# A change to a kernel

A Trainium2 kernel in raw Bass. Each change is traced through the code before it is run; then its result is given, and at the end why.

## The inputs

From the reference program:

~~~python
D_MODEL = 1024
BATCH = 1
SEQ = 512
DEPTH = 2
GRID_W = 64
CHUNK = 128
EPS = 1e-6
MIX_WIDTH = D_MODEL
RET_HEADS = 8
RET_DH = (MIX_WIDTH // 2) // RET_HEADS
RET_WIDTH = RET_HEADS * RET_DH
ROPE_BASE = 10000.0
NA_HEADS = 8
NA_DH = (MIX_WIDTH // 2) // NA_HEADS
NA_WIDTH = NA_HEADS * NA_DH
NA_WIN_R = 8
NA_WIN_C = 16
NA_QBLK = 16
AB_IN_DIM = 4 * RET_WIDTH + 3 * NA_WIDTH
SSD_INNER = 2 * D_MODEL
SSD_HEADDIM = 64
SSD_HEADS = SSD_INNER // SSD_HEADDIM
SSD_GROUPS = 4
SSD_HPG = SSD_HEADS // SSD_GROUPS
SSD_STATE = 128
SSD_CONV = 5
SSD_XBC = SSD_INNER + 2 * SSD_GROUPS * SSD_STATE
SSD_IN_DIM = SSD_INNER + SSD_XBC + 2 * SSD_HEADS
FFN_DIM = 2816
FFN_CONV = 3
N_EVEN = (DEPTH + 1) // 2
N_ODD = DEPTH // 2
CHUNK_2 = 64
N_MIXERS = 4
N_A = len(range(0, DEPTH, N_MIXERS))
N_B = len(range(1, DEPTH, N_MIXERS))
N_C = len(range(2, DEPTH, N_MIXERS))
N_D = len(range(3, DEPTH, N_MIXERS))
Q_BLOCK = 128
MLA_HEADS = 16
MLA_NOPE = 64
MLA_ROPE = 32
MLA_V = 64
def setup_inputs(seed=0):
    out = dict(first_inputs(seed))
    for name, value in second_inputs(seed + 1).items():
        if name != "x":
            out[name + "_2"] = value
    return out
def setup_inputs(seed=0):
    import zlib
    import numpy as np
    out = dict(_drawn_inputs(seed))
    spreads = {}
    factors = {'c_conv_b': 2.952,
     'norm_mix_2': 6.07,
     'norm_ffn_2': 3.682,
     'mla_q_norm_2': 8.0,
     'mla_kv_norm_2': 8.0,
     'mla_q_gain_2': 8.0,
     'mla_k_gain_2': 8.0,
     'mlstm_head_norm_2': 8.0}
    for name, (base, spread) in spreads.items():
        noise = np.random.default_rng([zlib.crc32(name.encode()), seed]).standard_normal(out[name].shape)
        drawn = base * np.exp(spread * noise) if base else spread * noise
        out[name] = __import__('jax').numpy.asarray(drawn.astype(out[name].dtype))
    for name, factor in factors.items():
        out[name] = (out[name] * factor).astype(out[name].dtype)
    return out
~~~

## The kernel

This version passes the check below. Parts that the changes do not touch are left out, as marked.

~~~python
import math
from contextlib import ExitStack
import numpy as np
import concourse.bass as bass
from concourse import mybir
F32 = mybir.dt.float32
F32R = mybir.dt.float32r
ALU = mybir.AluOpType
ACT = mybir.ActivationFunctionType
AX = mybir.AxisListType
P = 128
SEQ = 512
# ... lines 13 to 19 left out
NA_HEADS = 8
GRID_W = 64
ROWS = SEQ // GRID_W
WIN_R, WIN_C, QBLK = 8, 16, 16
# ... lines 24 to 26 left out
MLA_HEADS, MLA_QK, MLA_NOPE, MLA_ROPE = 16, 96, 64, 32
Q_RANK, KV_RANK = 384, 256
# ... lines 29 to 38 left out
STREAM = [("ab_in", 28), ("ab_out", 8), ("up0", 44), ("down0", 22), ("c_in", 41), ("c_out", 16),
          ("up1", 44), ("down1", 22), ("mla_d", 6), ("mla_q", 6), ("mla_kv", 4),
          ("mla_o", 8), ("mlp_up0", 32), ("mlp_down0", 32), ("ml_in", 25), ("ml_out", 8),
          ("mlp_up1", 32), ("mlp_down1", 32)]
FIRST = {}
_at = 0
for _name, _n in STREAM:
    FIRST[_name] = _at
# ... lines 47 to 53 left out
_at = 0
for _name, _n in COLS:
    COL[_name] = _at
    _at += _n
NCOLS = _at
# ... lines 59 to 79 stand in the diff
        cos, sin = np.cos(ang).T.astype(f), np.sin(ang).T.astype(f)
        c, s = np.zeros((P, SEQ), f), np.zeros((P, SEQ), f)
        for r in range(rows):
            c[base_row + r], s[base_row + r] = cos[r % half], sin[r % half]
        return c, s
# ... lines 85 to 90 stand in the diff
        k0 = min(max(c0 - WIN_C // 2, 0), GRID_W - SPAN)
        kcol = k0 + (np.arange(256) // ROWS)[None, :]
        start = np.clip(c0 + qcol - WIN_C // 2, 0, GRID_W - WIN_C)
        masks.append(np.where((kcol >= start) & (kcol < start + WIN_C), 0.0, NEG))
    mmask = np.zeros((P, SEQ))
    mmask[:64, SEQ - 64:] = NEG
    t = {"ident": np.eye(P), "ones": np.ones((P, P)),
         "blk64": (p // HD == np.arange(P)[None, :] // HD) / HD,
# ... lines 99 to 105 stand in the diff
    def __init__(self, base, r=None, step=4):
        self.base, self.r, self.step = base, r, step
    def __add__(self, k):
        return At(self.base + k, self.r, self.step)
    def half(self):
# ... lines 111 to 113 left out
    def value(self, mult=1, plus=0):
        b = self.base * mult + plus
        return b if self.r is None else self.r * (self.step * mult) + b
def tiles(eng, lo, hi, group=4):
    trips = (hi - lo) // group
    if trips >= 2:
        with eng.Fori(0, trips) as r:
            for c in range(group):
                yield At(lo + c, r, group)
        lo += trips * group
    for m in range(lo, hi):
        yield At(m)
def build(nc, A, stop=None):
    with ExitStack() as ctx:
        sems = {}
        def sem(name):
            if name not in sems:
                sems[name] = ctx.enter_context(nc.semaphore(name))
            return sems[name]
# ... lines 133 to 159 left out
        over_a, _ = place("over_a", 4 * SEQ, at=a_at)
# ... lines 161 to 165 left out
        bank = [ctx.enter_context(nc.psum_tensor(f"bank{i}", [P, SEQ], F32)) for i in range(8)]
        def tile(m, lo=0, hi=P):
# ... lines 168 to 183 left out
        def table_map(kind, at):
            out = {}
            for n, w in TABLES[kind]:
# ... lines 187 to 196 left out
        MLA_T = table_map("mla", 38 * SEQ)
        CONSTS = {EPS: 0, MLA_QK * EPS: 1, 4 * EPS: 28}
        def const(v, lo=0, hi=P):
# ... lines 200 to 212 left out
            slot = i.base % 4
            sp.dma_start(wraw[:, slot * BLOCK:(slot + 1) * BLOCK],
                         A["w"][bass.ds(i.value(), 1), :, :] if i.r is not None else A["w"][i.base:i.base + 1])\
                .then_inc(sem(f"w_loaded{slot}"), 16)
# ... lines 217 to 238 stand in the diff
                sp_pairs(sp, f)
                rest = FIRST[f"mlp_down{f}"] + 4
                for i in tiles(sp, rest, NBLOCKS if f else first_pair(1) + 2):
                    sp.wait_ge(sem("w_used"), i.value(1, extra(rest) - 3))
                    sp_load(sp, i)
        def sp_rotary(sp, n):
# ... lines 245 to 247 left out
            out, src = rot_swap(n), tile(ROTARY[n])
            for lo in range(0, P, 32):
                a = lo + 32 if lo // 32 % 2 == 0 else lo - 32
                sp.dma_start(out[lo:lo + 32, :], src[a:a + 32, :]).then_inc(sem(f"moved{n % 2}"), 16)
        def sp_shift(sp):
            sp.wait_ge(sem("v_turned"), 4)
            for lo, x in ((0, 0), (HD, 1)):
# ... lines 255 to 260 stand in the diff
                ssd_load(sp, 5)
            ssd_load(sp, 2 * j + 6)
            ssd_load(sp, 2 * j + 7)
        def act_split(act, i):
# ... lines 265 to 315 left out
        UP_OF = ["ab_in", "up0", "c_in", "up1", "mla_d", "mlp_up0", "ml_in", "mlp_up1"]
        NORM_G = [("mix_pre", 0), ("ffn_pre", 0), ("mix_pre", 8), ("ffn_pre", 8),
                  ("mix2", 0), ("ffn2", 0), ("mix2", 8), ("ffn2", 8)]
        POSTED = (1, 2, 3, 4)
        def act_rsqrt(act, src, dst, scale, eps, done, lo=0, hi=P, power=-0.5):
            act_order(act, act.activation(dst, src, ACT.Ln, bias=const(eps, lo, hi), scale=scale))
            act.activation(dst, dst, ACT.Exp, scale=power).then_inc(sem(done), 1)
        X_PIECES = (0, 2, 4)
        def act_norm(act, n):
            g, g0 = NORM_G[n]
            for m in range(KT):
                if n == 0:
                    if m == 0:
                        act.wait_ge(sem("moved0"), 32)
                    elif m in X_PIECES:
                        act.wait_ge(sem(f"moved{X_PIECES.index(m)}"), 16)
# ... lines 332 to 335 left out
                    act.wait_ge(sem("x_ready"), 8 * (n - 1) + m + 1)
# ... lines 337 to 355 left out
        def dve_norm_sum(dve, n, lo, hi):
            for m in range(lo, hi):
                dve.wait_ge(sem("norm_sq"), 8 * n + m + 1)
                ins = dve.tensor_tensor(mt(0), mt(0), mt(m), ALU.add)
# ... lines 360 to 398 left out
        AHEAD = {"up0": ffn_block, "up1": ffn_block, "c_in": early_block}
# ... lines 400 to 407 left out
        def dve_scaled(dve, name, m, norm, out, done, scale=None, view=None, hi=P):
# ... lines 409 to 411 left out
            src, by = bank[m.base % 4][0:hi, :], rstd[0:hi, :]
            if view:
                src, by = src.rearrange(view, r=ROWS), by.rearrange(view, r=ROWS)
            if scale is None:
                dve.tensor_tensor(out, src, by, ALU.mult).then_inc(sem(done), 1)
            else:
                dve.scalar_tensor_tensor(out=out, in0=src, scalar=scale, in1=by, op0=ALU.mult, op1=ALU.mult)\
                    .then_inc(sem(done), 1)
        def pe_up(pe, name, norm, segments, between=None):
            b0 = FIRST[name]
            first = 3 if norm in POSTED else 2
            pe_up_first(pe, b0, norm, (0, 0, 1) if norm in POSTED else (0, 3) if norm else (0, 2))
            if between:
                for m in range(first):
                    between(pe, m)
            for lo, hi, read, more in segments:
# ... lines 428 to 430 left out
                for m in tiles(pe, max(lo, first), hi):
# ... lines 432 to 435 left out
                    for k in range(KT):
                        mm = three(pe, bank[m.base % 4][:, :], w_parts(i, k * P), hn_parts(k), k == 0, k == KT - 1)
                        if m.r is None and m.base == first and k == (1 if norm in POSTED else 3):
# ... lines 439 to 494 left out
        def dve_columns(dve, src, n):
            dve.wait_ge(sem("column_turned"), n)
            dve_order(dve, dve.tensor_copy(stats[:, 4:4 + NT], src))
        def dve_tokens(dve, name, lo, out, banked, done):
            for t in range(NT):
# ... lines 500 to 503 left out
                dve.tensor_scalar(out(t), bank[(lo + t) % 4][:, :], stats[:, 4 + t:5 + t], None, ALU.mult)\
                    .then_inc(sem(done), 1)
        def wait_up(eng, name, m):
            eng.wait_ge(sem("w_used"), m.value(1, FIRST[name] + 1 + extra(FIRST[name])))
        def act_high(act, name, k):
            src, ready, _ = MIXERS[name]
# ... lines 510 to 513 left out
            act.activation(ahi[:, c:c + SEQ], src(k), ACT.Copy).then_inc(sem("a_hi"), 1)
# ... lines 515 to 520 left out
        def act_down(act, name, K, begun):
            b0 = FIRST[name]
            for lo, hi in ((0, 4), (4, K - 2), (K - 2, K)):
                for k in tiles(act, lo, hi):
# ... lines 525 to 528 left out
        def dve_down(dve, name, K, begun):
            b0 = FIRST[name]
            for lo, hi in ((0, 4), (4, K - 2), (K - 2, K)):
                for k in tiles(dve, lo, hi):
# ... lines 533 to 540 left out
        def pe_down(pe, name, K, d, free):
# ... lines 542 to 548 left out
            for lo, hi in ((2, last),) if name in FIRST_ROWS else ((0, 1), (1, last)):
                for k in tiles(pe, lo, hi):
# ... lines 551 to 628 left out
        def dve_post(dve, name, K, d, g, g0):
# ... lines 630 to 642 left out
            for i, c in enumerate(HALVES):
# ... lines 644 to 647 left out
                dve.tensor_tensor(x, x, y, ALU.add).then_inc(sem("x_ready" if i else "post_unit"), 1)
# ... lines 649 to 653 left out
            dve.tensor_tensor(xt(1), xt(1), mt(1), ALU.add).then_inc(sem("x_ready"), 1)
            for m in range(2, KT + 2):
                if m == 3:
                    dve.wait_ge(sem("post_unit"), 10 * d + 5)
                    dve.tensor_tensor(xt(2), xt(2), mt(2), ALU.add).then_inc(sem("x_ready"), 1)
# ... lines 659 to 662 left out
        def pool_post(pool, d):
            pool.wait_ge(sem("x_ready"), 8 * d + 3)
            for m in range(3, KT):
                pool.wait_ge(sem("post_unit"), 10 * d + m + 3)
                pool.tensor_tensor(xt(m), xt(m), mt(m), ALU.add).then_inc(sem("x_ready"), 1)
        def dve_add(dve, name, K, d):
            for m in range(KT + 1):
                if m < KT:
                    wait_down(dve, name, K, d, m)
                    dve.tensor_tensor(xt(m), xt(m), bank[m][:, :], ALU.add).then_inc(sem("x_ready"), 1)
# ... lines 673 to 689 left out
        def act_ffn_up(act, f):
            b0 = FIRST[f"up{f}"]
            for lo, hi in ((0, 4), (4, 40), (40, 44)):
                for m in tiles(act, lo, hi):
# ... lines 694 to 699 left out
                    if m.base >= 4:
                        act.wait_ge(sem("ffn_hidden"), m.half().value(1, 22 * f - 1))
# ... lines 702 to 706 left out
        def dve_ffn_up(dve, f):
            b0 = FIRST[f"up{f}"]
            for lo, hi in ((0, 4), (4, 40), (40, 44)):
                for m in tiles(dve, lo, hi):
# ... lines 711 to 723 left out
                    dve.scalar_tensor_tensor(out=c[:, 1:SEQ], in0=u[:, 0:SEQ - 1], scalar=col("fw", m + 132 * f),
                                             in1=c[:, 1:SEQ], op0=ALU.mult, op1=ALU.add).then_inc(sem("ffn_left"), 1)
                    dve.wait_ge(sem("ffn_left"), m.value(1, 44 * f + 1))
                    dve.scalar_tensor_tensor(out=c[:, 0:SEQ - 1], in0=u[:, 1:SEQ], scalar=col("fw", m + (132 * f + 88)),
                                             in1=c[:, 0:SEQ - 1], op0=ALU.mult, op1=ALU.add).then_inc(sem("ffn_conv"), 1)
# ... lines 729 to 745 left out
        def first_pair(f):
            return FIRST[f"mlp_up{f}"] + PLAIN
# ... lines 748 to 757 left out
        SUM_AT = {"s1": 0, "s2": 1, "s3": 2, "s4": 3}
# ... lines 759 to 772 left out
        HALF_N = SEQ // 2
# ... lines 774 to 785 left out
        def quarter_hi(f, q, n):
            freed, half = {"a11": (4, 0), "s1": (4, 1), "a12": (5, 0), "s2": (5, 1), "s3": (2, 0), "s4": (2, 1),
# ... lines 788 to 820 left out
        def act_mlp_up(act, f):
# ... lines 822 to 832 left out
            def high(q, n):
# ... lines 834 to 837 left out
                if q in SUM_AT:
                    act.wait_ge(sem("sum_dve"), summed(f, q, n))
                    src = sum_raw(q)
                else:
                    wait_block(act, f, n, q == "a22")
                    src = block_raw(f, n, q)
                act.activation(quarter_hi(f, q, n), src, ACT.Copy).then_inc(sem("w_hi"), 1)
# ... lines 845 to 930 left out
        def dve_mlp_up(dve, f):
            name, norm = f"mlp_up{f}", 5 + 2 * f
            g, g0 = NORM_G[norm]
            def tokens(t):
                half = slice(0, HALF_N) if t == "t4" else slice(HALF_N, SEQ)
# ... lines 936 to 968 left out
            def low(q, n):
                dve.wait_ge(sem("w_hi"), split(f, q, n))
                src = sum_raw(q) if q in SUM_AT else block_raw(f, n, q)
                dve.tensor_tensor(quarter_low(q, n), src, quarter_hi(f, q, n), ALU.subtract).then_inc(sem("w_lo"), 1)
            def sum_w(n):
                dve.wait_ge(sem("w_used"), used(f, "s2", n))
                dve.wait_ge(sem("sum_copied"), w_copied(f, n))
                dve.tensor_tensor(pair_bank(n, "w"), pair_bank(n, "z"), w_copy(n), ALU.add).then_inc(sem("sum_dve"), 1)
            def sum_c(n):
                dve.wait_ge(sem("w_used"), used(f, "s3", n))
                dve.tensor_tensor(pair_tile(n, 1, 1), pair_bank(n, "z"), w_copy(n), ALU.add).then_inc(sem("sum_dve"), 1)
# ... lines 980 to 1036 left out
        def pe_mlp_up(pe, f, norm):
            pe_up(pe, f"mlp_up{f}", norm, [(2, 4, None, 0), (4, PLAIN, "mlp_relu", 32 * f - 3)])
            def product(q, n, c, start=False):
# ... lines 1040 to 1044 left out
                for j in range(4):
                    if t:
                        ah, al = tok_hi[:, token(t, j)], tok_lo[:, token(t, j)]
                    else:
                        half = slice(HALF_N, SEQ) if q == "s4" else slice(0, HALF_N)
# ... lines 1050 to 1080 left out
        def dve_softplus(dve, k, y, t, stages=(0, 1, 2, 3)):
# ... lines 1082 to 1085 left out
            if 1 in stages:
                dve.wait_ge(sem("sp_exp"), k + 1)
                dve.tensor_scalar(w, u, 1.0, None, ALU.add).then_inc(sem("sp_w"), 1)
# ... lines 1089 to 1125 left out
        def pe_softmax(pe, n0, items, soft, turned, turn_banks, first, before, hook, begun, part=None, turn_ahead=False):
# ... lines 1127 to 1162 left out
        def act_softmax(act, n0, items, soft, turned, turn_banks, hook, part=None):
# ... lines 1164 to 1218 left out
        def stat(kind, n, e, count=1):
# ... lines 1220 to 1254 left out
        def act_ab_up(act):
            for lo, hi in ((0, 4), (4, 12), (12, 16), (16, 20), (20, 28)):
                for m in tiles(act, lo, hi):
# ... lines 1258 to 1266 left out
                    if lo == 16:
                        if m.base == 16:
                            act_exp_ln(act)
                            act.wait_ge(sem("sp_done"), 1)
                            act.wait_ge(sem("tables_loaded"), 16)
# ... lines 1272 to 1311 left out
        ROTARY = (0, 4, 1, 5, 2, 6, 3, 7)
        def rot_swap(n):
            return sq[:, 0:SEQ] if n == 7 else mT[:, (2 + n % 2) * SEQ:(3 + n % 2) * SEQ]
        def dve_rotary(dve, n, parts=(0, 1, 2)):
            t, x = rot_swap(n), tile(ROTARY[n])
            if n == 0:
                dve.wait_ge(sem("tables_loaded"), 16)
                dve.wait_ge(sem("ab_read"), 8)
            if 0 in parts:
                dve.wait_ge(sem(f"moved{n % 2}"), (32, 16)[n % 2] + 64 * (n // 2 + 1))
# ... lines 1322 to 1324 left out
            if 2 in parts:
                dve.wait_ge(sem("rot_sin"), n + 1)
                dve.tensor_tensor(x, x, t, ALU.add).then_inc(sem("rot_done"), 1)
        def rows(h):
# ... lines 1329 to 1374 left out
        def dve_ret_arg(dve, h):
            if h == 0:
                dve.wait_ge(sem("tables_loaded"), 16)
# ... lines 1378 to 1491 left out
        def pool_na_tables(pool):
            pool.wait_ge(sem("tables_loaded"), 16)
# ... lines 1494 to 1611 left out
        Z0 = FIRST["c_in"] + 25
# ... lines 1613 to 1625 left out
        def act_c_up(act):
# ... lines 1627 to 1630 left out
            for lo, hi in C_SPANS:
                for m in c_tiles(act, lo, hi):
                    act_next(act, "c_in", m)
# ... lines 1634 to 1654 left out
        def dve_c_up(dve):
            def taps(m, between=None):
                c, u = cbuf(m), ubuf(m)
                dve.wait_ge(sem("c_center"), m.value())
                for i, (tap, s) in enumerate(((1, -1), (0, -2), (3, 1), (4, 2))):
# ... lines 1660 to 1662 left out
                    dve.scalar_tensor_tensor(out=o, in0=a, scalar=col("cw", m + (24 * tap - 1)), in1=o, op0=ALU.mult,
                                             op1=ALU.add).then_inc(sem("c_conv" if i == 3 else "c_tap"), 1)
                    if i == 0 and between:
                        dve_next(dve, "c_in", between)
            dve_first_split(dve, "c_in", 2)
            dve_scaled(dve, "c_in", At(0), 2, ssd_dt, "c_read", hi=64)
            dve_dt(dve, 0)
            for lo, hi in C_SPANS:
                for m in c_tiles(dve, lo, hi):
                    if lo == 1 and m.base == 1:
                        dve_next(dve, "c_in", m)
                    dve_scaled(dve, "c_in", m, 2, ubuf(m), "c_u")
# ... lines 1675 to 1688 left out
        def dve_z(dve, j):
            dve.wait_ge(sem("w_used"), Z0 + j + 1)
# ... lines 1691 to 1693 left out
        def dve_dt(dve, m):
            if m == 0:
                dve.wait_ge(sem("c_read"), 1)
                dve_order(dve, dve.tensor_scalar(ssd_dt, ssd_dt, col("dtb", 0, 0, 64), None, ALU.add))
            if m < 4:
                dve_softplus(dve, 1, ssd_dt, ssd_tmp, (m,))
            if m == 3:
# ... lines 1701 to 1703 left out
                dve.wait_ge(sem("tables_loaded"), 32)
# ... lines 1705 to 1725 left out
        def pe_dt(pe, stage):
# ... lines 1727 to 1731 left out
            if stage == 1:
                pe.wait_ge(sem("gates_small"), 1)
                pe.wait_ge(sem("tables_loaded"), 32)
# ... lines 1735 to 1745 left out
        def ssd_load(eng, h):
            s = A["cs"]
            src = bass.AP(tensor=s.tensor, offset=s.offset + h * SEQ, ap=[[0, P], [32 * SEQ, 2], [1, SEQ]])
            dst = ssd_row(h, 0, 2).rearrange("p (d s) -> p d s", d=2)
            eng.dma_start(dst, src).then_inc(sem(f"decay_loaded{h % 6}"), 16)
        def pool_decays(pool):
            pool.wait_ge(sem("cs_row"), 2)
            pool.dma_start(A["cs"], ssd_cs).then_inc(sem("rows_stored"), 16)
            def raised(h):
# ... lines 1755 to 1759 left out
                for d, out in enumerate((ssd_raised(h), ssd_back(h))):
                    ins = pool.tensor_tensor(out.rearrange("p (t j) -> p t j", t=NT),
                                             ssd_row(h, d).rearrange("p (t j) -> p t j", t=NT),
                                             wide(ssd_bias(h, 0, d), [64, NT], [0, P]), ALU.add)
# ... lines 1764 to 1772 left out
            def added(j):
# ... lines 1774 to 1776 left out
                if j % 4:
                    pool.tensor_tensor(ssd_squares(1), ssd_squares(1), ssd_squares(0), ALU.add).then_inc(sem("squares_added"), 1)
# ... lines 1779 to 1812 left out
        def pe_ssd(pe):
# ... lines 1814 to 1829 left out
            def z_rows(j, lo, hi):
                if lo == 0:
                    pe.wait_ge(sem("w_lo"), Z0 + j + 1)
                    if j:
                        pe.wait_ge(sem("ssd_z"), j)
                for k in range(lo, hi):
                    mm = three(pe, bank[5][:, :], w_parts(At(Z0 + j), k * P), hn_parts(k), k == 0, k == KT - 1)
# ... lines 1837 to 1864 left out
        def act_ssd(act):
            def square(j):
# ... lines 1867 to 1869 left out
                elif j:
# ... lines 1871 to 1894 left out
            for q in range(64):
                if q % 4 == 0:
                    act_split(act, At(Z0 + q // 4 + 3))
# ... lines 1898 to 1919 left out
        def dve_ssd(dve):
            def skip(j):
                y = tile(XC + j)
                dve.wait_ge(sem("ssd_valued"), 4 * (j + 1))
                dve.scalar_tensor_tensor(out=y, in0=y, scalar=col("dskip", j), in1=bank[6 + j % 2][:, :], op0=ALU.mult,
                                         op1=ALU.add).then_inc(sem("ssd_y"), 1)
# ... lines 1926 to 1931 left out
            for q in range(64):
                if q % 4 == 0:
                    dve_split(dve, At(Z0 + q // 4 + 3))
# ... lines 1935 to 1963 left out
        mla = {n: arena[:, MLA_T[n]:MLA_T[n] + w] for n, w in TABLES["mla"]}
# ... lines 1965 to 1969 left out
        def mla_stat(kind, n, e, count=1):
            c = (4, 12, 20, 24)[kind] + n % (4, 4, 2, 2)[kind] * 2 + e
            return stats[:, c:c + count]
        def q_plain(j, lo=0, hi=P):
            return tile(j, lo, hi)
        def q_turned_rope(g, lo=0, hi=P):
            return tile(8 + g, lo, hi)
        def k_plain(j, lo=0, hi=P):
            return tile(12 + j, lo, hi)
        def k_rope(g, lo=0, hi=P):
            return tile(20 + g, lo, hi)
        def mla_turned(n):
            a = 24 * SEQ if n % 4 == 3 else MLA_T["mmask"] + TABLE_WORDS["mla"] + n % 2 * 1024
            return arena[:, a:a + 1024]
        def mla_turn_banks(n):
            return (6, 7) if n % 2 == 0 else (7, 6)
        def krope_sq():
# ... lines 1987 to 1994 stand in the diff
            return over_hn[:, i * SEQ:(i + 1) * SEQ]
        def q_rope(g):
            return hn_tile(5 + g)
        def rope_squares(g, x):
# ... lines 1999 to 2034 left out
                act.wait_ge(sem("mla_raw"), m + 1)
# ... lines 2036 to 2038 left out
        def act_latent_root(act, i):
            a, b, _, n = RMS[i]
            act.wait_ge(sem("mla_sum"), b)
            act_rsqrt(act, bank[5 + i][:, :], latent_rstd[i], 1.0 / n, EPS, "mla_rstd")
# ... lines 2043 to 2052 left out
        def dve_latent_norm(dve, i):
# ... lines 2054 to 2056 left out
            dve.wait_ge(sem("mla_rstd"), i + 1)
# ... lines 2058 to 2065 left out
                dve.tensor_tensor(latent_parts(m)[1], tile(32 + m), latent_parts(m)[0], ALU.subtract).then_inc(sem("mla_low"), 1)
        def dve_rope_key(dve, stage):
            raw = tile(37)
            if stage == 0:
                dve.wait_ge(sem("mla_raw"), 6)
# ... lines 2071 to 2083 stand in the diff
                if m == 3:
                    pe_latent_sums(pe, 0)
            pe_up(pe, "mla_d", 4, [(2, 4, None, 0), (4, 6, "mla_raw", -3)], between)
        UNITS = [(kind, i if kind == "rope" else 2 * i + x) for i in range(4) for x, kind in ((0, "rope"), (0, "q"), (1, "q"))]
        UNITS += [(kind, j) for j in range(8) for kind in ("k", "v")]
        PROJ = [(FIRST["mla_q"] + u // 2, u % 2 * 3 * P, 3, 0) for u in range(12)]
# ... lines 2090 to 2096 stand in the diff
            return At(FIRST["mla_q"] + MLA_SPLITS.index(i) + 2)
        def wait_proj(eng, i):
            if LAST[i]:
                eng.wait_ge(sem("w_used"), PROJ[i][0] + 1)
            else:
                eng.wait_ge(sem("proj_done"), i + 1 - sum(LAST[:i]))
        def pe_mla_proj(pe):
            def wait_read(i):
                kind, j = UNITS[i]
                if kind == "rope":
                    pe.wait_ge(sem("rope_read"), 3 * j + 3)
                elif kind == "q":
                    pe.wait_ge(sem("pair_read"), j + 1)
                elif kind == "k":
                    pe.wait_ge(sem("key_read"), j + 1)
                else:
                    pe.wait_ge(sem("proj_read"), j + 1)
            def project(i):
                b, c, kt, k0 = PROJ[i]
# ... lines 2116 to 2126 stand in the diff
                for k in range(kt):
                    if UNITS[i][0] == "v":
                        t = UNITS[i][1] % NT * P
                        w, a = [part[:, t:t + P] for part in latent_parts(k0 + k)], w_parts(At(b), k * SEQ, SEQ)
                    else:
# ... lines 2132 to 2152 stand in the diff
                    pe.wait_ge(sem("mla_raw"), 6)
                for b in range(NT):
                    c = 2 * (4 * p + b)
                    mm = pe.matmul(bank[1][:, c:c + 2], pair_squares(p)[:, b * P:(b + 1) * P],
                                   wide(mla["half"][:, 0:1], [HD, 2]), start=True, stop=True)
                mm.then_inc(sem("head_sum"), 1)
# ... lines 2159 to 2165 stand in the diff
                    .then_inc(sem("head_sum"), 1)
            for i in range(len(UNITS) + 2):
                if i < len(UNITS):
# ... lines 2169 to 2178 stand in the diff
                    if kind == "q":
                        query_sums(j)
                    if kind == "k":
                        key_sums(j)
                if i in MLA_EARLY:
                    pe_mla_step(pe, MLA_EARLY[i])
        def act_mla_proj(act):
            def square_pair(s, src):
                if s >= 3:
                    act.wait_ge(sem("head_sum"), s - 2)
                act.activation(pair_squares(s), src[:, :], ACT.Square).then_inc(sem("pair_read"), 1)
            def read(i):
                kind, j = UNITS[i]
                wait_proj(act, i)
                src = bank[UNIT_BANK[i]]
                if kind == "rope":
                    act.activation(q_rope(j), src[:, :], ACT.Copy, scale=col("qgr")).then_inc(sem("rope_read"), 1)
                    for x, mask in enumerate(("even32", "odd32")):
                        if j >= 2:
                            act.wait_ge(sem("pair_sq"), 2 * (j - 2) + x + 1)
                        act.activation(rope_squares(j, x), src[:, :], ACT.Square, scale=col(mask)).then_inc(sem("rope_read"), 1)
                elif kind == "q":
                    act.activation(q_plain(j), src[:, :], ACT.Copy, scale=col("qgn"))
                    square_pair(j, src)
                elif kind == "k":
                    square_pair(8 + j, src)
                else:
                    a = j % NT * DM + j // NT * SEQ
                    act.activation(vs_mla[:, a:a + SEQ], src[:, :], ACT.Copy).then_inc(sem("proj_read"), 1)
# ... lines 2208 to 2212 left out
            for i in range(len(UNITS) + 2):
                if i < len(UNITS):
                    read(i)
                if i in MLA_SPLITS:
# ... lines 2217 to 2223 stand in the diff
                    act_rsqrt(act, bank[1][:, 0:64], q_scale, 1.0, MLA_QK * EPS, "q_scaled")
                    act.wait_ge(sem("q_scaled"), 1)
                    act.activation(q_minus, q_scale, ACT.Copy, scale=-1.0).then_inc(sem("q_scaled"), 1)
                if i == len(UNITS):
                    key_root(7)
                if i >= 2 and UNITS[i - 2] in [("k", j) for j in range(7)]:
                    key_root(UNITS[i - 2][1])
                if i == 27:
                    act_mla_soft(act, (2, 4))
        def pool_mla(pool):
            for s in range(16):
                pool.wait_ge(sem("pair_read"), s + 1)
                if s < 8:
                    pool.wait_ge(sem("rope_read"), s // 2 * 3 + 2 + s % 2)
                else:
                    pool.wait_ge(sem("krope"), 1)
                other = rope_squares(s // 2, s % 2) if s < 8 else krope_sq()
                pool.tensor_tensor(pair_squares(s), pair_squares(s), other, ALU.add).then_inc(sem("pair_sq"), 1)
        def dve_key(dve, j, parts=("plain", "rope")):
# ... lines 2243 to 2247 left out
            if "rope" in parts:
                for e in range(2):
                    lo = j % 2 * MLA_ROPE + e * HD
                    ins = dve.tensor_tensor(k_rope(j // 2, lo, lo + MLA_ROPE), krope(lo, lo + MLA_ROPE), by[lo:lo + MLA_ROPE, :],
                                            ALU.mult)
# ... lines 2253 to 2278 stand in the diff
                if i == 26:
                    dve_mla_soft(dve, (0, 1))
                if 2 <= i < 28 and UNITS[i - 2][0] == "k":
                    dve_key(dve, UNITS[i - 2][1])
# ... lines 2283 to 2286 left out
        def mla_item(n):
            j, b, e2 = n // 8 * 2 + n % 2, mla_block(n), n % 2 * 2
            w, heads_, m = (b + 1) * P, (2 * j, 2 * j + 1), 4 * j + b
            return {"w": w, "score": [bank[e2 + e][:, 0:w] for e in range(2)], "shared": False,
                    "bias": [mla["mmask"][:, SEQ - w:SEQ]] * 2,
                    "scale": [q_scale[:, 2 * m + e:2 * m + e + 1] for e in range(2)], "minus": q_minus[:, 2 * m:2 * m + 2],
                    "v": [[vs_mla[:, t * DM + h * HD:t * DM + (h + 1) * HD] for t in range(b + 1)] for h in heads_],
                    "out": [bank[4 + j % 2][rows(e)[0]:rows(e)[1], b * P:(b + 1) * P] for e in range(2)]}
# ... lines 2295 to 2298 left out
        def pe_mla_step(pe, s):
            n0 = len(NA_ITEMS)
            def scores(s):
                g, b = s // 4, mla_block(2 * s)
                w, c = (b + 1) * P, b * P
                if s == 0:
                    pe.wait_ge(sem("pair_read"), 8)
                    pe.wait_ge(sem("q_built"), 4)
# ... lines 2307 to 2312 left out
                for x in range(2):
                    for e in range(2):
                        lo, hi = rows(e)
                        pe.matmul(bank[2 * x + e][:, 0:w], q_plain(2 * g + x, lo, hi)[:, c:c + P],
                                  k_plain(2 * g + x, lo, hi)[:, 0:w], start=True, stop=False)
                for x in range(2):
                    for e in range(2):
                        lo = x * MLA_ROPE + e * HD
                        pe.matmul(bank[2 * x + e][:, 0:w], q_turned_rope(g, lo, lo + MLA_ROPE)[:, c:c + P],
                                  k_rope(g, lo, lo + MLA_ROPE)[:, 0:w], start=False, stop=True).then_inc(sem("item_scored"), 1)
# ... lines 2323 to 2337 left out
            def values(n):
# ... lines 2339 to 2344 left out
                elif n % 8 < 2:
# ... lines 2346 to 2397 left out
        def dve_mla_soft(dve, part):
            n0 = len(NA_ITEMS)
            def maxima(n):
# ... lines 2401 to 2406 left out
                for e in range(2):
                    dve.wait_ge(sem("item_scored"), 2 * (n0 + n) + e + 1)
                    ins = dve.tensor_tensor_reduce(out=mla_soft(n, e)[:, 0:w], in0=it["score"][e], in1=it["bias"][e], scale=1.0,
                                                   scalar=NEG, op0=ALU.add, op1=ALU.max, accum_out=mla_stat(2, n, e))
# ... lines 2411 to 2465 left out
        ml_small = over_a[:, 3 * SEQ:4 * SEQ]
# ... lines 2467 to 2484 left out
        def act_ml_up(act):
            act_first_split(act, "ml_in", 6)
            for m in map(At, range(1, ML_O)):
# ... lines 2488 to 2497 left out
        def dve_ml_up(dve):
# ... lines 2499 to 2502 left out
            for m in map(At, range(1, ML_O)):
# ... lines 2504 to 2509 left out
                if m.base in (12, 16):
                    half = m.base // 4 - 3
                    dve_tokens(dve, "ml_in", 9 + 4 * half, lambda t: vs_ml[:, t * DM + half * SEQ:t * DM + (half + 1) * SEQ],
                               3 + 3 * half, "ml_read")
# ... lines 2514 to 2520 left out
        def dve_ml_weights(dve):
# ... lines 2522 to 2524 left out
            dve.tensor_tensor(w_s.rearrange("p (t g) -> p t g", t=NT), cv, gv, ALU.add).then_inc(sem("ml_w"), 1)
        def pe_ml_gates(pe, stage):
            if stage == 0:
                pe.wait_ge(sem("sp_done"), 3)
                for i, src in enumerate((ml_g, ml_f)):
                    for t in range(NT):
                        mm = pe.transpose(bank[4 + i][:, t * NGATE:(t + 1) * NGATE], src[:, t * P:(t + 1) * P],
                                          ident[0:NGATE, 0:NGATE])
                    mm.then_inc(sem("gates_turned"), 1)
            if stage == 1:
                pe.wait_ge(sem("gates_small"), 2 + 2)
                pe.wait_ge(sem("tables_loaded"), 64)
# ... lines 2537 to 2565 left out
        def pool_ml(pool):
# ... lines 2567 to 2572 left out
            def column(n):
# ... lines 2574 to 2580 left out
                else:
                    pool.wait_ge(sem("ml_pooled"), n)
                    ins = pool.tensor_tensor(out, out, ml_probs(n)[:, 0:SEQ - t * P], ALU.add)
                ins.then_inc(sem("ml_pooled"), 1)
            def squares(h):
                pool.wait_ge(sem("group_sq"), 2 * h + 2 + 16)
                pool.tensor_tensor(sq[:, 0:SEQ], sq[:, 0:SEQ], sq[:, SEQ:2 * SEQ], ALU.add).then_inc(sem("squares_added"), 1)
# ... lines 2588 to 2720 left out
        def dve_ml(dve):
# ... lines 2722 to 2728 left out
            def clamp(n):
# ... lines 2730 to 2732 left out
                dve.tensor_scalar(ml_clamped(n), bc_ml[:, h * SEQ + t * P:h * SEQ + (t + 1) * P],
                                  w_s[:, t * 4 + h:t * 4 + h + 1], CAP, ALU.add, ALU.min).then_inc(sem("ml_clamped"), 1)
# ... lines 2735 to 2742 left out
            for n in range(16):
# ... lines 2744 to 2746 left out
                dve.wait_ge(sem("tables_loaded"), 64)
# ... lines 2748 to 2791 left out
        def hidden(kind, base):
            def ready(eng, k):
                eng.wait_ge(sem(kind), k.value(1, base + 1))
            return ready
        def hidden_banks(kind, total):
            def free(pe, m):
                if m < 4:
                    pe.wait_ge(sem(kind), total - 3 + m)
# ... lines 2800 to 2805 left out
        MIXERS = {"ab_out": (ab_src, ab_ready, ab_free), "c_out": (ssd_src, ssd_ready, ssd_free),
# ... lines 2807 to 2839 left out
        def _(sp):
            def load_x(i):
                lo, hi = (X_PIECES + (KT,))[i:i + 2]
                sp.dma_start(xT[:, lo * SEQ:hi * SEQ].rearrange("p (k s) -> p k s", k=hi - lo),
                             A["x"][lo * P:hi * P].rearrange("(k p) s -> p k s", p=P)).then_inc(sem(f"moved{i}"), 16)
# ... lines 2845 to 2853 left out
                sp.wait_ge(sem("x_ready"), 56 + m + 1)
# ... lines 2855 to 2857 left out
        def _(pool):
# ... lines 2859 to 2862 left out
            pool.dma_start(arena[:, AB_T["blk64"]:AB_T["blk64"] + TABLE_WORDS["ab"]], A["t_ab"])\
                .then_inc(sem("tables_loaded"), 16)
# ... lines 2865 to 2867 left out
            pool.wait_ge(sem("x_ready"), 8)
            pool.dma_start(arena[:, SSD_T["stepF"]:SSD_T["stepF"] + TABLE_WORDS["step"]], A["t_step"])\
                .then_inc(sem("tables_loaded"), 16)
# ... lines 2871 to 2874 left out
            pool.wait_ge(sem("x_ready"), 24)
            pool.dma_start(arena[:, MLA_T["mmask"]:MLA_T["mmask"] + TABLE_WORDS["mla"]], A["t_mla"])\
                .then_inc(sem("tables_loaded"), 16)
# ... lines 2878 to 2880 left out
            pool.dma_start(arena[:, ML_T["stepF"]:ML_T["stepF"] + TABLE_WORDS["step"]], A["t_step"])\
                .then_inc(sem("tables_loaded"), 16)
# ... lines 2883 to 2966 left out
def lay_out(inp):
# ... lines 2968 to 2992 left out
    c_in = a("c_w_in")[0]
# ... lines 2994 to 3000 left out
    query = np.concatenate([uq[:, hs, lo:hi].reshape(Q_RANK, P) for g in range(0, MLA_HEADS, 4) for hs, lo, hi in
# ... lines 3002 to 3043 left out
    rows = [rpb.reshape(NA_HEADS, -1)[:, s:s + RPB_READ] for s in (15 * (15 - c) + 7 - r for c in range(QBLK) for r in range(ROWS))]
# ... lines 3045 to 3060 left out
~~~

## The check

Each version is built for the chip and then run in the instruction-level simulator with its race detector on. The run must end, and the outputs must be finite and agree with the reference within bounds. A version can fail by a data race, a semaphore race, a deadlock, NaN or inf, wrong values, a read of memory that it has not written, or a refusal by the build. The simulator fills memory that was never written with NaN and refuses most reads of bytes that still belong to an earlier tile. The race detector takes semaphore waits and drains, with what follows from them, as order. Queue order serves between TensorE's matmuls and transposes, except in the row-tile case below; on another engine it does not order a compute instruction's write after an earlier compute instruction's read, whatever the distance. It also counts as data races, when nothing orders them, two engines on one PSUM bank and 32-partition quadrant, reads included; two matmuls from different row tiles of one tiling mode into one bank and quadrant; and two Pool instructions in which different Q7 cores both read or both write the same 16 partitions, the cores being counted from each operand's start partition. A wait on an engine's compute instruction covers its earlier compute instructions. Most reads of SBUF or PSUM bytes last written under another tensor's name are refused, padding included.

## Change 1, to the kernel above

~~~diff
--- before.py
+++ after.py
@@ -59,21 +59,13 @@
 TABLES = {"base": [("ident", P), ("ones", P)],
           "ab": [("blk64", P), ("centre", P), ("cos", SEQ), ("sin", SEQ), ("dist", WIDE - 1), ("namask", 3 * 256)],
           "step": [("stepF", WIDE), ("stepB", WIDE)],
-          "mla": [("mmask", SEQ), ("mcos", SEQ), ("msin", SEQ), ("mrot", P), ("half", P)]}
+          "mla": [("mmask", SEQ), ("mcos", SEQ), ("msin", SEQ), ("half", P)]}
 TABLE_WORDS = {k: sum(n for _, n in v) for k, v in TABLES.items()}
 RPB_READ = 48 * 15
 def shape_tables():
     p = np.arange(P)[:, None]
     u = np.arange(WIDE)[None, :] - 385
     f = np.float32
-    def rotation(half, width, first):
-        m = np.zeros((P, width), f)
-        for c in range(width):
-            if c % (2 * half) < half:
-                m[first + c + half, c] = -1.0
-            else:
-                m[first + c - half, c] = 1.0
-        return m
     def angles(half, base_row, rows):
         inv = (f(1.0) / (f(10000.0) ** (np.arange(half, dtype=f) / f(half)))).astype(f)
         ang = np.arange(SEQ, dtype=f)[:, None] * inv[None, :]
@@ -85,6 +77,7 @@
     cos, sin = angles(32, 0, P)
     sin = np.where(np.arange(P)[:, None] % HD < HD // 2, -sin, sin)
     mcos, msin = angles(16, 0, P)
+    msin = np.where(np.arange(P)[:, None] % MLA_ROPE < MLA_ROPE // 2, -msin, msin)
     qcol = (np.arange(P) // ROWS)[:, None]
     masks = []
     for c0 in (0, 16, 48):
@@ -99,7 +92,7 @@
          "centre": np.eye(P) - (p // HD == np.arange(P)[None, :] // HD) / HD,
          "cos": cos, "sin": sin, "dist": np.arange(WIDE - 1)[None, :] - 384 - p,
          "namask": np.concatenate(masks, 1), "stepF": u >= p, "stepB": u < p, "mmask": mmask,
-         "mcos": mcos, "msin": msin, "mrot": rotation(16, P, 0),
+         "mcos": mcos, "msin": msin,
          "half": p // HD == np.arange(P)[None, :] // HD}
     return {k: np.concatenate([t[n].astype(f) for n, _ in v], 1) for k, v in TABLES.items()}
 class At:
@@ -217,22 +210,28 @@
         def sp_stream(sp):
             sp_load(sp, At(2))
             sp_load(sp, At(3))
-            rows = FIRST["c_in"] + 17
+            rows, query = FIRST["c_in"] + 17, FIRST["mla_q"]
             for i in map(At, range(4, 32)):
                 sp.wait_ge(sem("w_used"), i.value(1, -3))
                 sp_load(sp, i)
                 if i.base >= 22 and i.base < 30:
                     sp_rotary(sp, i.base - 22)
             sp_shift(sp)
-            for lo, hi in ((32, rows), (rows, Z0 + 5), (Z0 + 5, Z0 + 18), (Z0 + 18, first_pair(0) + 2)):
+            for lo, hi in ((32, rows), (rows, Z0 + 5), (Z0 + 5, Z0 + 18), (Z0 + 18, query + 4), (query + 4, query + 9),
+                           (query + 9, first_pair(0) + 2)):
                 if lo == rows:
                     sp.wait_ge(sem("rows_stored"), 16)
                     sp.wait_ge(sem("dt_rows"), 3)
                     for h in range(5):
                         ssd_load(sp, h)
-                for i in tiles(sp, lo, hi) if lo != Z0 + 5 else map(At, range(lo, hi)):
+                if lo == query + 4:
+                    sp_mla_rotary(sp, 0)
+                    sp_mla_rotary(sp, 1)
+                for i in tiles(sp, lo, hi) if lo not in (Z0 + 5, query + 4) else map(At, range(lo, hi)):
                     sp.wait_ge(sem("w_used"), i.value(1, -3))
                     sp_load(sp, i)
+                    if lo == query + 4 and i.base - lo in (1, 2, 4):
+                        sp_mla_rotary(sp, {1: 2, 2: 3, 4: 4}[i.base - lo])
                     if lo == Z0 + 5:
                         sp_rows(sp, i.base - lo)
             for f in range(2):
@@ -255,6 +254,22 @@
                 sp.dma_start(vs_na[lo:lo + HD, 0:6 * SEQ].rearrange("p (t x s) -> p t x s", t=3, x=2)[:, :, 1, :],
                              vs_na[HD - lo:P - lo, x * SEQ:(6 + x) * SEQ].rearrange("p (t x s) -> p t x s", t=3, x=2)[:, :, x, :])\
                     .then_inc(sem("v_shifted"), 16)
+        def mla_moved(i):
+            return sem(f"moved{i % 2}"), (288, 272)[i % 2] + 128 * (i // 2 + 1)
+        def sp_mla_rotary(sp, i):
+            if i == 1:
+                sp.wait_ge(sem("krope"), 2)
+            else:
+                sp.wait_ge(sem("rope_read"), 3 * (i - (i > 0)) + 1)
+            if i == 3:
+                sp.wait_ge(sem("krope"), 4)
+            elif i >= 2:
+                sp.wait_ge(sem("q_built"), i // 2)
+            src = krope() if i == 1 else q_rope(i - (i > 0))
+            half = MLA_ROPE // 2
+            for lo in range(0, P, half):
+                a = lo + half if lo // half % 2 == 0 else lo - half
+                sp.dma_start(mla_sin(i)[lo:lo + half, :], src[a:a + half, :]).then_inc(mla_moved(i)[0], 16)
         def sp_rows(sp, j):
             sp.wait_ge(sem("ssd_exp"), 4 * (j + 1))
             if j == 0:
@@ -1987,8 +2002,8 @@
             return over_a[:, 0:SEQ]
         def krope(lo=0, hi=P):
             return over_a[lo:hi, 2 * SEQ:3 * SEQ]
-        def mla_sin():
-            return over_a[:, 3 * SEQ:4 * SEQ]
+        def mla_sin(i):
+            return over_a[:, (3 - i % 2 * 2) * SEQ:(4 - i % 2 * 2) * SEQ]
         def mla_rq(j):
             return sq[:, 0:SEQ] if j % 2 == 0 else rstd[:, :]
         def hn_tile(i):
@@ -2071,13 +2086,12 @@
                 dve.scalar_tensor_tensor(out=krope_sq(), in0=raw, scalar=0.5, in1=raw, op0=ALU.mult, op1=ALU.mult).then_inc(sem("krope"), 1)
                 dve.tensor_scalar(krope(), raw, col("kgr"), None, ALU.mult).then_inc(sem("krope"), 1)
             else:
-                dve.wait_ge(sem("q_turned"), 2)
-                dve.wait_ge(sem("q_built"), 1)
-                dve_rotate(dve, krope(), bank[5], "krope")
+                dve_rotate(dve, krope(), 1, "krope")
                 dve.wait_ge(sem("krope"), 3)
-                dve.tensor_tensor(krope(), krope(), mla_sin(), ALU.add).then_inc(sem("krope"), 1)
-        def dve_rotate(dve, x, turned, done):
-            dve.tensor_tensor(mla_sin(), turned[:, :], mla["msin"], ALU.mult).then_inc(sem(done), 1)
+                dve.tensor_tensor(krope(), krope(), mla_sin(1), ALU.add).then_inc(sem("krope"), 1)
+        def dve_rotate(dve, x, i, done):
+            dve.wait_ge(*mla_moved(i))
+            dve.tensor_tensor(mla_sin(i), mla_sin(i), mla["msin"], ALU.mult).then_inc(sem(done), 1)
             dve_order(dve, dve.tensor_tensor(x, x, mla["mcos"], ALU.mult))
         def pe_mla_up(pe):
             def between(pe, m):
@@ -2090,7 +2104,6 @@
         PROJ += [(FIRST["mla_kv"] + j // 4 * 2 + x, j % 4 * (2 * P, 0)[x], 2, 3) for j in range(8) for x in range(2)]
         LAST = [all(later[0] != PROJ[i][0] for later in PROJ[i + 1:]) for i in range(len(PROJ))]
         UNIT_BANK = [(0, 2, 3)[u % 3] for u in range(12)] + [(2, 7)[j // 7] if kind == "v" else (7, 3, 4, 5, 3, 7, 4, 5)[j] for kind, j in UNITS[12:]]
-        ROPE_BANK = (4, 4, 5, 6)
         MLA_EARLY = {26: 0, 28: 1}
         MLA_SPLITS = [0, 2, 4, 6, 8, 10, 12, 16, 22]
         def mla_split(i):
@@ -2116,11 +2129,7 @@
                 pe.wait_ge(sem("w_lo"), b + 1)
                 pe.wait_ge(sem("mla_low"), k0 + kt)
                 earlier = [u for u in range(i) if UNIT_BANK[u] == UNIT_BANK[i]]
-                if UNITS[i] == ("k", 2):
-                    pe.wait_ge(sem("q_sin"), 2)
-                elif UNITS[i] == ("k", 3):
-                    pe.wait_ge(sem("q_sin"), 3)
-                elif earlier:
+                if earlier:
                     wait_read(earlier[-1])
                 elif i == 0:
                     pe.wait_ge(sem("mla_raw"), 5)
@@ -2132,21 +2141,6 @@
                         w, a = w_parts(At(b), c + k * P), latent_parts(k0 + k)
                     mm = three(pe, bank[UNIT_BANK[i]][:, :], w, a, k == 0, k == kt - 1)
                 mm.then_inc(sem("w_used" if LAST[i] else "proj_done"), 1)
-            def turn_rope(g):
-                pe.wait_ge(sem("rope_read"), 3 * g + 1)
-                if g == 0:
-                    pe.wait_ge(sem("tables_loaded"), 48)
-                elif g == 1:
-                    pe.wait_ge(sem("q_sin"), 1)
-                elif g == 2:
-                    pe.wait_ge(sem("krope"), 3)
-                else:
-                    pe.wait_ge(sem("mla_rstd"), 2)
-                pe.matmul(bank[ROPE_BANK[g]][:, :], mla["mrot"], q_rope(g), start=True, stop=True).then_inc(sem("q_turned"), 1)
-            def turn_key():
-                pe.wait_ge(sem("krope"), 2)
-                pe.wait_ge(sem("mla_rstd"), 1)
-                pe.matmul(bank[5][:, :], mla["mrot"], krope(), start=True, stop=True).then_inc(sem("q_turned"), 1)
             def query_sums(p):
                 pe.wait_ge(sem("pair_sq"), p + 1)
                 if p == 0:
@@ -2159,7 +2153,7 @@
             def key_sums(j):
                 pe.wait_ge(sem("pair_sq"), 8 + j + 1)
                 if j == 0:
-                    pe.wait_ge(sem("q_sin"), 4)
+                    pe.wait_ge(sem("mla_rstd"), 2)
                 else:
                     pe.wait_ge(sem("head_rsqrt"), j)
                 pe.matmul(bank[6][:, :], mla["half"], pair_squares(8 + j), start=True, stop=True)\
@@ -2169,10 +2163,7 @@
                     project(i)
                 if 1 <= i <= len(UNITS):
                     kind, j = UNITS[i - 1]
-                    if kind == "rope":
-                        turn_rope(j)
                 if i == 2:
-                    turn_key()
                     pe_latent_sums(pe, 1)
                 if i >= 2:
                     kind, j = UNITS[i - 2]
@@ -2217,7 +2208,7 @@
                     act_split(act, mla_split(i))
                 if i == 3:
                     act_latent_root(act, 1)
-                if i == 8:
+                if i == 6:
                     act_latent_high(act, 1)
                 if i == 13:
                     act.wait_ge(sem("head_sum"), 8)
@@ -2253,26 +2244,22 @@
                 ins.then_inc(sem("head_normed"), 1)
         def dve_mla_proj(dve):
             def rope(g):
-                dve.wait_ge(sem("q_turned"), g + 1 + (g > 0))
+                i = g + (g > 0)
                 if g == 0:
                     dve.wait_ge(sem("tables_loaded"), 48)
-                elif g == 1:
-                    dve.wait_ge(sem("krope"), 4)
-                else:
-                    dve.wait_ge(sem("q_built"), g)
-                dve_rotate(dve, q_rope(g), bank[ROPE_BANK[g]], "q_sin")
+                dve_rotate(dve, q_rope(g), i, "q_sin")
                 dve.wait_ge(sem("q_sin"), g + 1)
-                dve.tensor_tensor(q_turned_rope(g), q_rope(g), mla_sin(), ALU.add).then_inc(sem("q_built"), 1)
+                dve.tensor_tensor(q_turned_rope(g), q_rope(g), mla_sin(i), ALU.add).then_inc(sem("q_built"), 1)
             for i in range(len(UNITS) + 2):
                 if i in MLA_SPLITS:
                     dve_split(dve, mla_split(i))
                 if i == 4:
                     dve_latent_norm(dve, 1)
-                if 1 <= i <= len(UNITS) and UNITS[i - 1][0] == "rope":
-                    rope(UNITS[i - 1][1])
+                if 2 <= i < len(UNITS) and UNITS[i - 2][0] == "rope":
+                    rope(UNITS[i - 2][1])
                 if i == 2:
                     dve_rope_key(dve, 1)
-                if i == 9:
+                if i == 7:
                     dve_latent_low(dve, 1)
                 if i == 12:
                     dve.wait_ge(sem("krope"), 4)
~~~

### Trace

1. Hunks in order.
- TABLES["mla"] loses `mrot`, so its width falls from 3·512+256 = 1792 to 1664 words; `rotation` goes; `msin` takes a minus sign on rows with p%32 < 16.
- `sp_stream`: spans are cut at query+4 and query+9, with five `sp_mla_rotary` calls.
- New `mla_moved` and `sp_mla_rotary`: 8 DMAs each on moved0/moved1.
- `mla_sin(i)`: over_a slot 3 for even i, slot 1 for odd i.
- `dve_rope_key` and `dve_rotate`: wait on moved, read SBUF instead of PSUM.
- PE: ROPE_BANK, `turn_rope`, `turn_key` and the q_sin waits for k2, k3 go; `key_sums(0)` waits on mla_rstd 2.
- ACT `act_latent_high(1)` moves from i=8 to 6; DVE `dve_latent_low(1)` from 9 to 7; `rope(g)` one trip later.

2. Sign. The old matrix gave column c with c%32 < 16 the value -x[c+16], and otherwise x[c-16]. The DMA copies rows a = lo±16 in blocks of 16, and the new `msin` is negative on the first 16 of each 32. The product is the same.

3. Semaphore bases. moved0 holds 32 after the loads (`act.wait_ge(sem("moved0"), 32)`), then n = 0,2,4,6 of `sp_rotary` add 4·64 = 256: 288. moved1 holds 16+256 = 272. Eight DMAs add 128. i=0, 2, 4 wait for 416, 544, 672; i=1, 3 for 400, 528. Could i=2's increments fill i=0's count? i=2 is issued after q_built 1, which follows DVE's wait for 416. i=3 is issued after krope 4, behind the wait for 400. i=4 follows q_built 2. Each wait is for the full total, as the Trainium skill's DMA page requires.

4. Buffer reuse. i=2 overwrites slot 3, last read by the add that raises q_built to 1; i=4 overwrites what q_built 2 guards; i=3 overwrites slot 1, guarded by krope 4. The sources: `q_rope(g)` is written by the first of the three rope_read increments, so 1, 4, 7, 10 fit; `krope` is written at krope 2. DVE's in-place `x * mcos` starts after the moved wait, hence after the DMA has read x. Who else uses over_a slot 1 in this phase stands partly in lines left out; the printed `krope_sq` and `krope` use slots 0 and 2.

5. Deadlock? FIRST["mla_q"] = 231. SP has loaded up to 234 before rotary(0), which needs rope_read 1: unit 0, block 231. Rotary(1) needs krope 2 from stage 0. Loads 235, 236 need w_used 232, 233 (units 1, 3). Rotary(2) needs rope_read 4 (unit 3, block 232) and q_built 1: DVE trip 2, whose split of 234 has its block. Load 237 needs w_used 234 (unit 5); rotary(3) needs unit 6 on block 234, split at trip 2, and krope 4, also trip 2. Loads 238, 239 need w_used 235, 236 (units 7, 9; blocks 234, 235, split at trips 2 and 4). Rotary(4) needs rope_read 10 (unit 9) and q_built 2 (DVE trip 5). DVE's ropes stand at trips 2, 5, 8, 11; ACT splits 237 at trip 8, loaded before rotary(3). `act_latent_high(1)` at trip 6 follows DVE's norm at trip 4. No cycle in the printed waits.

6. Slots. Block 235 onward uses `map(At, ...)` and 240 onward uses `tiles`; `i.base % 4` still gives block mod 4, since a group adds multiples of 4. The count of loads is unchanged.

7. PSUM without the turns. k2 is the first user of bank 4 in UNIT_BANK and k3 of bank 5, so `earlier` is empty. Does k3 race with the root's read of bank 5? PE waits on mla_low, from DVE after `dve.wait_ge(sem("mla_rstd"), i + 1)`; that orders the ACT read. For bank 6, `key_sums(0)` waits for mla_rstd 2, after `act_latent_root(1)`. Both close.

8. Waits that went with the removed PE blocks: rope_read, q_sin 1, 2, 3, 4, krope 2 and 3, mla_rstd 1 and 2, and `if g == 0: pe.wait_ge(sem("tables_loaded"), 48)`. The last ordered PE behind Pool's DMA of A["t_mla"] into the arena. Does PE still read that table? `query_sums(p)` reads `wide(mla["half"][:, 0:1], [HD, 2])` and `key_sums` reads `mla["half"]`. Both remain.

9. First read: PE trip 3, where UNITS[1] = ("q", 0) calls `query_sums(0)`. Before it PE has waited for w_lo up to 233, mla_low 3, mla_raw 6, rope_read 3 (bank 0 for unit 3) and pair_sq 1. Does any of these carry tables_loaded 48?
- DVE's wait stands in `rope(0)`, trip 2, after the split of 234. w_lo 233 is the split of block 232, before trip 0. mla_low 3 and mla_raw 6 are also earlier.
- rope_read and pair_read come from ACT, which reads `col(...)`, not the mla table.
- pair_sq 1 comes from Pool after pair_read 1 and rope_read 2. Pool issued the table DMA earlier, but issue is not completion; the DMA page names the completion semaphore as the only order.
- `pe_latent_sums(1)` and Pool's lines 2878 to 2880 are left out; no printed use there needs the table.

10. Could a later chain rescue it? PE's first w_lo that lies behind DVE trip 2's table wait is 236 (block 235, split at trip 4), needed by unit 8. Trips 3, 4, 6 and 7 of PE run `query_sums(0)` to (3) before that. So the matmuls on `half` have no printed order after the DMA write. In time the load starts long before, so the values would be right; between a DMA's write and a matmul's read the race detector takes only semaphore waits and drains, with what follows from them, as order.

11. Table layout: `mla_turned` starts at mmask + TABLE_WORDS["mla"], which moves down 128 words with the table and does not overlap `half`.

12. Weighing: arithmetic, DMA counts, buffer reuse and progress close. The one open fault is PE reading `mla["half"]` with its table wait removed, and it holds on every schedule because no printed wait replaces it. The forecast is a data race between the t_mla DMA and the `query_sums(0)` matmuls; a wait in an unseen line would be the only way to a pass.

Verdict before the run: it fails with a data race (chance of passing: 13 in 100).

### Result

The version failed with a data race.

~~~text
RaceCondition: Single-core race (core 0)
READ(arena_63) without proper synchronization with prior op WRITE(arena_63) that updates tables_loaded to 48, but this READ only waited on tables_loaded >= 32. The prior op is SDMA packets on SWDGE queue 0 (qPoolDynamic) engines 0,1,2,3,4,5,6,7,8,9,10,11,12,13,14,15 (#4 on engine 0).
Prior Instruction I-1120 :  PL DMACopy wait:S[x_ready]>=24 out=[dt.float32@arena_63_set+19456:[[24094, 128], [1, 1664]]] in=[dt.float32@in_t_mla_set:[[1664, 128], [1, 1664]]] queue=qPoolDynamic mode=Copy oob_is_err=True cce_op=AluOpType.bypass single_packet=False ant_dge_precooked=False  update:S[tables_loaded]+=16
Current Instruction I-14205 :  PE Matmult wait:S[mla_raw]>=6 out=[dt.float32@bank1_set:[[512, 128], [1, 2]]] in=[dt.float32@arena_63_set+20992:[[24094, 128], [64, 2]], dt.float32@over_hn_64_set:[[8192, 128], [1, 128]]] start_tensor_calc=True stop_tensor_calc=True tile_size=(128, 128) tile_position=(0, 0) 
~~~

## Trying a fix

Steps 8 and 9 found it: the `Matmult` into `bank1_set` is `query_sums(0)` reading `mla["half"]`, at arena word 20992 inside the 1664-word load from 19456. PE holds only `tables_loaded` 32. The wait for 48 goes before that first read; `key_sums` follows in PE order.

~~~diff
--- before.py
+++ after.py
@@ -2145,4 +2145,5 @@
                 pe.wait_ge(sem("pair_sq"), p + 1)
                 if p == 0:
+                    pe.wait_ge(sem("tables_loaded"), 48)
                     pe.wait_ge(sem("mla_raw"), 6)
                 for b in range(NT):
~~~

PE now waits for the full count of the `t_mla` load before its first read of `half`, and every later read on PE follows that wait. The load's own wait is for `x_ready` 24, and DVE already waits for the same 48 in trip 2, so no cycle arises. The risk that remains is a fault the first one hid, most likely an earlier use of `over_a` slot 1 in a left-out line; the printed waits close. Chance of passing: 83 in 100.

The patched version passed the check.

The run confirms that PE's reads of `half` are ordered behind the full load and that the rest of change 1 passes this check; the patched version was not run on a chip. The patch cures the fault: it puts one removed wait back, before the first read that still needs it, and takes back nothing else of the change. Later reads, `key_sums` included, follow in PE's order, so no second place needs mending.

## Why change 1 failed

The rule, from the Trainium skill's DMA page, is that only the full completion increment shows that a DMA's data has landed; that Pool issued the load earlier does not order a PE read after it. Before the change the wait in `turn_rope(0)` stood on PE ahead of each of PE's printed reads of the table, `half` included. On a chip nothing orders the read after the load either; stale words would give wrong sums, though the load starts long before and would likely have landed (not run).

The trace in hindsight. The forecast was right, and by the true cause. Steps 8 to 10 decided it and hold: the removed wait listed, the first surviving read found in `query_sums(0)`, the chains to DVE's wait followed. Step 9 left lines 2878 to 2880 and `pe_latent_sums` open, and step 4 other users of over_a slot 1. The failing run settles the first: no unseen wait had brought PE to 48. The patched version, which adds only that wait, settles the second, and the rotary DMAs with it, for the check.

To carry over. When a block of one engine is removed because its result is no longer needed, list its waits and look for later reads and writes, on that engine or on engines that it signals, which relied on them and have no other order. Here it was a read of another column range of the same DMA-loaded table.
